# A change to a kernel

A Trainium2 kernel in raw Bass. Each change is traced through the code before it is run; then its result is given, and at the end why.

## The inputs

From the reference program:

~~~python
D_MODEL = 1024
BATCH = 1
SEQ = 256
DEPTH = 1
CONV_WIDTH = 512
CONV_K = 3
N_HEADS = 8
HEAD_DIM = 64
V_DIM = 2 * HEAD_DIM
ATTN_QK = N_HEADS * 2 * HEAD_DIM
ATTN_V = N_HEADS * V_DIM
Q_BLOCK = 128
N_BUCKETS = 32
MAX_DISTANCE = 128
N_EXPERTS = 32
TOP_K = 4
D_EXPERT = D_MODEL
SWIGLU_ALPHA = 1.702
SWIGLU_LIMIT = 7.0
MOE_BLOCK = 256
D_IN = 3 * CONV_WIDTH + 2 * ATTN_QK + ATTN_V + 2 * D_MODEL
EPS = 1e-6
kernel_name = "hybrid_conv_diffattn_moe_adaln_block"
_drawn_inputs = setup_inputs
def setup_inputs(seed: int = 0) -> dict:
    key = jax.random.key(seed)
    ks = jax.random.split(key, 32)
    f32 = jnp.float32
    L = DEPTH
    def nrm(k, shape, scale):
        return jax.random.normal(k, shape, f32) * scale
    return {
        'x': nrm(ks[0], (BATCH, SEQ, D_MODEL), 1.0),
        'c': nrm(ks[1], (BATCH, D_MODEL), 1.0),
        'w_ada': nrm(ks[2], (L, D_MODEL, 6 * D_MODEL), 0.5 * D_MODEL ** -0.5),
        'b_ada': nrm(ks[3], (L, 6 * D_MODEL), 0.02),
        'norm1_g': 1.0 + nrm(ks[4], (L, D_MODEL), 0.02),
        'norm2_g': 1.0 + nrm(ks[5], (L, D_MODEL), 0.02),
        'w_in': nrm(ks[6], (L, D_MODEL, D_IN), D_MODEL ** -0.5),
        'conv_w': nrm(ks[7], (L, CONV_K, CONV_WIDTH), CONV_K ** -0.5),
        'conv_b': nrm(ks[8], (L, CONV_WIDTH), 0.02),
        'w_out_conv': nrm(ks[9], (L, CONV_WIDTH, D_MODEL), CONV_WIDTH ** -0.5),
        'lambda_q1': nrm(ks[10], (L, HEAD_DIM), 0.1),
        'lambda_k1': nrm(ks[11], (L, HEAD_DIM), 0.1),
        'lambda_q2': nrm(ks[12], (L, HEAD_DIM), 0.1),
        'lambda_k2': nrm(ks[13], (L, HEAD_DIM), 0.1),
        'subln_g': 1.0 + nrm(ks[14], (L, V_DIM), 0.02),
        'w_o_attn': nrm(ks[15], (L, ATTN_V, D_MODEL), ATTN_V ** -0.5),
        'w_merge': nrm(ks[16], (L, D_MODEL, D_MODEL), D_MODEL ** -0.5),
        'w_router': nrm(ks[17], (L, D_MODEL, N_EXPERTS), D_MODEL ** -0.5),
        'b_router': nrm(ks[18], (L, N_EXPERTS), 0.01),
        'w_gate_up': nrm(ks[19], (L, N_EXPERTS, D_MODEL, 2 * D_EXPERT), D_MODEL ** -0.5),
        'b_gate_up': nrm(ks[20], (L, N_EXPERTS, 2 * D_EXPERT), 0.02),
        'w_down': nrm(ks[21], (L, N_EXPERTS, D_EXPERT, D_MODEL), D_EXPERT ** -0.5),
        'b_down': nrm(ks[22], (L, N_EXPERTS, D_MODEL), 0.02),
        'rel_bias_table': nrm(ks[23], (N_BUCKETS, N_HEADS), 0.5),
        'normf_g': 1.0 + nrm(ks[24], (D_MODEL,), 0.02),
    }
def setup_inputs(seed=0):
    import zlib
    import numpy as np
    out = dict(_drawn_inputs(seed))
    spreads = {}
    factors = {'norm1_g': 4.313,
     'norm2_g': 27.712,
     'conv_b': 57.152,
     'lambda_q1': 200.0,
     'lambda_q2': 200.0,
     'subln_g': 179.748,
     'b_router': 56.64,
     'b_gate_up': 64.0,
     'b_down': 200.0,
     'normf_g': 24.77,
     'lambda_k2': 6.813,
     'rel_bias_table': 7.046}
    for name, (base, spread) in spreads.items():
        noise = np.random.default_rng([zlib.crc32(name.encode()), seed]).standard_normal(out[name].shape)
        drawn = base * np.exp(spread * noise) if base else spread * noise
        out[name] = __import__('jax').numpy.asarray(drawn.astype(out[name].dtype))
    for name, factor in factors.items():
        out[name] = (out[name] * factor).astype(out[name].dtype)
    return out
~~~

## The kernel

This version passes the check below. Parts that the changes do not touch are left out, as marked.

~~~python
import math
from contextlib import ExitStack
import numpy as np
import concourse.bass as bass
from concourse import mybir
F32 = mybir.dt.float32
F32R = mybir.dt.float32r
I32 = mybir.dt.int32
ALU = mybir.AluOpType
ACT = mybir.ActivationFunctionType
AX = mybir.AxisListType.X
P = 128
D = 1024
S = 256
KD = D // P
T = S // P
CONV = 512
KC = CONV // P
H = 8
HD = 64
VD = 2 * HD
NB = 32
MAX_DISTANCE = 128
E = 32
TOPK = 4
F = 1024
CAP = 64
LIMIT = 7.0
ALPHA = 1.702
EPS = 1e-6
LAM_INIT = 0.8 - 0.6 * math.exp(-0.3 * 0)
MASKED = -3.0e38
TAKEN = 3.0e38
SLOT = 2048
NSLOT = 12
UP_SLOTS = 8
TWICE = 6
ROUNDS = -(-S // CAP)
CATCH_UP = 8
LAST_PARTS = [(0, 0, 4), (1, 0, 5), (0, 1, 2), (1, 1, 7)]
V_G1, V_G2, V_CB, V_CW, V_SUB, V_C = 0, 8, 16, 20, 32, 33
NVEC = 41
M_SH1, M_SC1, M_SH2, M_SC2 = 0, 8, 24, 32
C_ID, C_TRI, C_ONE, C_IOTA, C_THR, C_PAIR, C_FLIP = 0, 128, 256, 384, 448, 452, 454
NCONST = 454 + 128
NSMALL = 1300
Q0, K0, V0, Q1, K1, V1, CB, CC, CU, GA0, GA1, GB0, GB1, OC0, OC1, WO0, WO1, MG0, MG1 = range(19)
PANEL_COL = {CB: 0, CC: 512, CU: 1024, Q0: 1536, Q1: 2048, K0: 2560, K1: 3072, V0: 3584, V1: 4096,
             GA0: 4608, GA1: 5120, GB0: 5632, GB1: 6144}
CHUNKS = [(p, j) for j in range(2) for p in (Q0, K0, V0)]
CHUNKS += [(p, j) for p in range(Q1, 19) for j in range(1 if p in (OC0, OC1) else 2)]
CHUNK_NO = {pj: n for n, pj in enumerate(CHUNKS)}
LAST_CHUNK = {p: CHUNK_NO[(p, 0 if p in (OC0, OC1) else 1)] for p in range(19)}
ADA_FROM = 3
STREAM = [("w", n) for n in range(ADA_FROM)]
_ada = [("ada", b, k) for b in (1, 2) for k in range(KD)]
for _n in range(ADA_FROM, len(CHUNKS)):
    STREAM.append(("w", _n))
    if _ada:
        STREAM.append(_ada.pop(0))
STAGE, WIDE, WIDE_UNTIL = 3, 5, 16
BUFFER, BEFORE, USES = {}, {}, {}
_last = {}
_uses = {b: 0 for b in range(WIDE)}
_wide = True
for _n in range(len(STREAM)):
    _wide = _wide and not (STREAM[_n][0] == "w" and STREAM[_n][1] > WIDE_UNTIL)
    _b = min(range(WIDE if _wide else STAGE), key=lambda b: _last.get(b, -1))
    BEFORE[_n] = _last.get(_b)
    _last[_b] = _n
    _uses[_b] += 1
    BUFFER[_n], USES[_n] = _b, _uses[_b]
FLIP_AFTER = 6
STAGE_ORDER = sorted(range(STAGE), key=lambda b: _last[b])
STAGE_LAST = [STREAM[_last[b]][1] for b in STAGE_ORDER]
AFTER = {7: [("att", 0)], 8: [("att", 1)], 9: [("att", 2)], 10: [("att", 3)], 11: [("att", 4)], 12: [("att", 5)],
         13: [("att", 6)], 14: [("att", 7)], 15: [("att", 8)], 16: [("att", 9)], 17: [("att", 10)],
         19: [("modt", 0)], 20: [("modt", 1)], 21: [("modt", 2)], 22: [("modt", 3)]}
CONV_TAPS, CONV_HI, CONV_LO, ROUTER_WEIGHTS, ROUTER_BIAS, BDOWN_SCALED = (18, 19, 20), 23, 24, 23, 25, 27
EARLY = {8: 0, 11: 1, 20: 2, 28: 3, 32: 4, 33: 5}
class Steps:
    def __init__(self, eng, sem):
        self.eng, self.sem, self.n, self.base = eng, sem, 0, None
    def value(self):
        return self.n if self.base is None else self.base + self.n
    def done(self, ins):
        self.n += 1
        return ins.then_inc(self.sem, 1)
    def wait(self):
        self.eng.wait_ge(self.sem, self.value())
def dap(ap, offset, dims):
    return bass.AP(tensor=ap.tensor, offset=ap.offset + offset, ap=dims)
def block_kernel(nc, x, c, w_ada, b_ada, norm1_g, norm2_g, w_in, conv_w, conv_b, w_out_conv,
                 lambda_q1, lambda_k1, lambda_q2, lambda_k2, subln_g, w_o_attn, w_merge,
                 w_router, b_router, w_gate_up, b_gate_up, w_down, b_down, rel_bias_table, normf_g,
                 consts, buckets, out):
    with ExitStack() as ctx:
        base = [(nc.sbuf_base + 31) // 32 * 32]
        def region(cols):
            cols = -(-cols // 8) * 8
            base[0] += 4 * cols
            return base[0] - 4 * cols
        def at(name, offset, cols, dt=F32):
            return nc.alloc_sbuf_tensor_at(name, [P, cols], dt, offset=offset)
        def sb(name, cols):
            return at(name, region(cols), cols)
        def sem(name):
            return ctx.enter_context(nc.semaphore(name))
        x_sb = sb("x_sb", T * D)[:, :].rearrange("p (t n) -> p t n", t=T)
        o_xn = region(2048)
        r_xn = at("r_xn", o_xn, 2048)
        o_ht = region(2048)
        r_ht = at("r_ht", o_ht, 2048)
        r_q = sb("r_q", 2048)
        o_k = region(2048)
        r_k = at("r_k", o_k, 2048)
        r_v = sb("r_v", 2048)
        o_bias = region(2048)
        r_bias = at("r_bias", o_bias, 2048)
        o_gb = region(2048)
        r_gb = at("r_gb", o_gb, 2048)
        r_work = sb("r_work", 2756)
        r_cu = sb("r_cu", 1544)
        cst = sb("cst", NCONST - 128)
        small = sb("small", NSMALL)
        o_gate, o_oh, o_ol, o_conv, o_bp = region(4096), region(2048), region(2048), region(2048), region(2048)
        o_stage = [region(SLOT) for _ in range(STAGE)]
        o_w = [region(SLOT) for _ in range(4)]
        o_hh, o_hl = region(2048), region(2048)
        assert base[0] <= nc.sbuf_usable_end
        r_gate = at("r_gate", o_gate, 4096)
        r_conv = at("r_conv", o_conv, 2048)
        stage = [at(f"stage{n}", o, SLOT) for n, o in enumerate([*o_stage, o_gate, o_gate + 8192])]
        w_hi = [at(f"w_hi{n}", o_w[2 * n], SLOT, F32R)[:, :].rearrange("p (k n) -> p k n", k=4) for n in range(2)]
        w_lo = [at(f"w_lo{n}", o_w[2 * n + 1], SLOT, F32R)[:, :].rearrange("p (k n) -> p k n", k=4) for n in range(2)]
        x_hi = at("x_hi", o_hh, 2048, F32R)[:, :].rearrange("p (k n) -> p k n", k=KD)
        x_lo = at("x_lo", o_hl, 2048, F32R)[:, :].rearrange("p (k n) -> p k n", k=KD)
        o_hi = at("o_hi", o_oh, 2048, F32R)[:, :].rearrange("p (k n) -> p k n", k=KD)
        o_lo = at("o_lo", o_ol, 2048, F32R)[:, :].rearrange("p (k n) -> p k n", k=KD)
        b_parts = at("b_parts", o_bp, 2048, F32R)
        b_hi = b_parts[:, 0:1024].rearrange("p (k n) -> p k n", k=KC)
        b_lo = b_parts[:, 1024:2048].rearrange("p (k n) -> p k n", k=KC)
        r_bada = at("r_bada", o_bp, 2048)
        ada_first = [at(f"ada_first{n}", o, SLOT)
                     for n, o in enumerate([o_oh, o_ol, o_k, o_gb, o_bias, o_oh, o_ol, o_k])]
        order = [o_xn, o_ht, o_bias, o_conv, o_bp, o_gate, o_oh, o_ol, o_gate + 8192,
                 *(o_stage[b] for b in STAGE_ORDER), *o_w, o_hh, o_hl]
        expert = [at(f"expert{n}", o, SLOT) for n, o in enumerate(order)]
        xn = r_xn[:, :].rearrange("p (t n) -> p t n", t=T)
        hT = r_ht[:, :].rearrange("p (k n) -> p k n", k=KD)
        qT = r_q[:, :].rearrange("p (k n) -> p k n", k=H)
        mT = r_q[:, :].rearrange("p (k n) -> p k n", k=KD)
        h_sb = r_q[:, :].rearrange("p (k n) -> p k n", k=KD)
        acc = r_q[:, :].rearrange("p (t n) -> p t n", t=T)
        kT = r_k[:, :].rearrange("p (k n) -> p k n", k=H)
        bgu = r_k[:, :]
        x1T = r_v[:, :].rearrange("p (k n) -> p k n", k=KD)
        v_sb = r_v[:, :].rearrange("p (t n) -> p t n", t=T)
        hankel = r_gb[:, :].rearrange("p (h n) -> p h n", h=H)
        glu, lin, sig, act_sb = (r_v[:, 512 * n:512 * n + 512] for n in range(4))
        bias_t = r_bias[:, :].rearrange("p (h n) -> p h n", h=H)
        ga = r_gate[:, 0:2048].rearrange("p (k n) -> p k n", k=KD)
        gb = r_gate[:, 2048:4096].rearrange("p (k n) -> p k n", k=KD)
        bada = r_bada[:, :].rearrange("p (b n) -> p b n", b=4)
        mod = [bada[:, b, :] for b in range(4)]
        bT = r_conv[:, 0:1024].rearrange("p (k n) -> p k n", k=KC)
        cT = r_conv[:, 1024:2048].rearrange("p (k n) -> p k n", k=KC)
        cu = r_cu[:, 0:1032].rearrange("p (k n) -> p k n", k=KC)
        flip = r_conv[:, 0:128]
        hot = r_conv[0:NB, 128:512]
        g_sb = r_conv[0:H, 512:896]
        rows = r_conv[0:NVEC, 896:1024]
        cs32 = r_cu[:, 1288:1544].rearrange("p (k n) -> p k n", k=KD)
        lam_rows = r_conv[0:1, 1280:1536].rearrange("p (a n) -> p a n", a=4)
        table = r_conv[0:NB, 1536:1544]
        lam_s = r_conv[0:1, 1544:1552]
        csig = r_conv[:, 1552:1560]
        nfb = r_gb[:, 0:D]
        g1b, g2b = r_gb[:, 0:D], r_gb[:, D:2 * D]
        logit = r_work[:, 0:768].rearrange("p (m n) -> p m n", m=2)
        attn = r_work[:, 768:1152]
        pT = r_work[:, 1152:1536]
        o_n = r_work[:, 1536:1792].rearrange("p (t n) -> p t n", t=T)
        junk = r_work[:, 1792:2048]
        xg = r_work[:, 0:512].rearrange("p (k n) -> p k n", k=KD)
        g_rows = r_cu[:, 512:1024]
        y2 = r_work[:, 512:1536]
        st = r_work[:, 1536:1792]
        wp = r_work[:, 1792:2048].rearrange("p (t n) -> p t n", t=T)
        g_hot = r_work[:, 2048:2176].rearrange("p (t n) -> p t n", t=T)
        sel = r_work[:, 2176:2240]
        aT = r_work[:, 2240:2752].rearrange("p (c n) -> p c n", c=4)
        ident = cst[:, C_ID:C_ID + 128]
        tri = cst[:, C_TRI:C_TRI + 128]
        ones = cst[:, C_ONE:C_ONE + 128]
        iota = cst[:, C_IOTA:C_IOTA + CAP]
        pair_sum = cst[:, C_PAIR:C_PAIR + 2]
        thr = cst[:, C_THR:C_THR + ROUNDS - 1]
        used_small = [0]
        def piece(n):
            used_small[0] += n
            assert used_small[0] <= NSMALL
            return small[:, used_small[0] - n:used_small[0]]
        vecT = piece(NVEC)
        modT = piece(48)
        a1 = piece(KD)
        a2 = piece(KD)
        wr = piece(KD * E).rearrange("p (k n) -> p k n", k=KD)
        wra = piece(KD * E).rearrange("p (k n) -> p k n", k=KD)
        wsh = piece(E)
        brb = piece(E)
        stat = piece(8)
        padded, minus_half = piece(2), piece(2)
        neg_max = piece(4)
        sums = piece(4)
        inv = piece(4)
        nlam = piece(1)
        sub = piece(1)
        oss = piece(2)
        ors = piece(2)
        lg = [piece(E + TOPK) for _ in range(T)]
        top = piece(8 * T).rearrange("p (t n) -> p t n", t=T)
        rep = piece(8 * T).rearrange("p (t n) -> p t n", t=T)
        left = piece((E + TOPK) * T).rearrange("p (t n) -> p t n", t=T)
        mask = piece(E * T).rearrange("p (t n) -> p t n", t=T)
        ex = piece(E * T).rearrange("p (t n) -> p t n", t=T)
        comb = piece(E * T).rearrange("p (t n) -> p t n", t=T)
        posm = piece(E * T).rearrange("p (t n) -> p t n", t=T)
        ntop = piece(T)
        wsum = piece(T)
        cntm = piece(1)
        over = piece(4)
        last_f = piece(1)
        scrap = piece(3)
        junk2 = r_cu[:, 0:512]
        last_pair = at("last_pair", region(8), 1, I32)
        ps = ctx.enter_context(nc.psum_tensor("ps", [P, 8, 512], F32))
        scratch = nc.dram_tensor("bias_rows", (H, 384), F32, kind="Internal").ap()
        first_landed = [sem(f"first{n}_landed") for n in range(KD)]
        stage_landed = [sem(f"stage{n}_landed") for n in range(WIDE)]
        slot_landed = [sem(f"slot{n}_landed") for n in range(NSLOT + TWICE)]
        ada_used, up_used, down_used = sem("ada_used"), sem("up_used"), sem("down_used")
        x_landed, rows_landed, ada_b_landed = sem("x_landed"), sem("rows_landed"), sem("ada_b_landed")
        ada_rest_landed = sem("ada_rest_landed")
        bada_cleared = sem("bada_cleared")
        bias_in, bias_out, bias_back = sem("bias_in"), sem("bias_out"), sem("bias_back")
        wr_landed, late_landed, nf_landed = sem("wr_landed"), sem("late_landed"), sem("nf_landed")
        vec_turned, vec_ready = sem("vec_turned"), sem("vec_ready")
        c_ready, lam_landed, lam_exp, lam_ready, lam_out = (sem("c_ready"), sem("lam_landed"), sem("lam_exp"),
                                                          sem("lam_ready"), sem("lam_out"))
        csig_ready = sem("csig_ready")
        g_made, g_ready, flip_done, flip_read, bias_whole = (sem("g_made"), sem("g_ready"), sem("flip_done"),
                                                             sem("flip_read"), sem("bias_whole"))
        sumsq, xn_ready, x_turned = sem("sumsq"), sem("xn_ready"), sem("x_turned")
        xT_act, xT_dve = sem("xT_act"), sem("xT_dve")
        mod_ready, mod_turned, modT_ready = sem("mod_ready"), sem("mod_turned"), sem("modT_ready")
        gate_rows, gates_ready, a1_ready = sem("gate_rows"), sem("gates_ready"), sem("a1_ready")
        half_done, hi_ready, lo_ready = sem("half_done"), sem("hi_ready"), sem("lo_ready")
        h_hi_ready, h_lo_ready, conv_hi, conv_lo = sem("h_hi_ready"), sem("h_lo_ready"), sem("conv_hi"), sem("conv_lo")
        oT_hi, m_ready, m_hi, m_lo = sem("oT_hi"), sem("m_ready"), sem("m_hi"), sem("m_lo")
        bank_free = [sem("bank0_free"), sem("bank1_free")]
        scores_done, scores_read, exp_done, attn_ready = (sem("scores_done"), sem("scores_read"),
                                                          sem("exp_done"), sem("attn_ready"))
        attn_turned, pT_ready, pv_done, osq_done, o_ready, o_turned, oT_ready = (
            sem("attn_turned"), sem("pT_ready"), sem("pv_done"), sem("osq_done"), sem("o_ready"),
            sem("o_turned"), sem("oT_ready"))
        conv_ready, x1_ready, x1_sumsq = sem("conv_ready"), sem("x1_ready"), sem("x1_sumsq")
        x1T_dve = sem("x1T_dve")
        x1_turned, x1T_ready, bias_r_done, bias_r_ready, wra_ready = (
            sem("x1_turned"), sem("x1T_ready"), sem("bias_r_done"), sem("bias_r_ready"),
            sem("wra_ready"))
        logits_done, lg_ready, ex_ready, mask_ready, pos_done, comb_ready, routed = (
            sem("logits_done"), sem("lg_ready"), sem("ex_ready"), sem("mask_ready"), sem("pos_done"),
# ... lines 274 to 290 left out
        def slot(j, parity):
            return NSLOT + j if j < TWICE and parity else j
        def wait_slot(eng, j, m, parity):
            eng.wait_ge(slot_landed[slot(j, parity)], 16 * m + 16 if j < TWICE else 16 * (2 * m + parity) + 16)
        def front_chunk(n):
            return stage[BUFFER[n]], stage_landed[BUFFER[n]], 16 * USES[n]
        def wait_chunk(eng, what):
            _, landed, value = front_chunk(STREAM.index(what))
            eng.wait_ge(landed, value)
        def wait_front_used(eng, what):
            if what[0] == "ada":
                eng.wait_ge(ada_used, KD * what[1] + what[2] + 1)
            else:
                eng.wait_ge(lo_ready, what[1] + 1)
        def wait_product(eng, p, h):
            eng.wait_ge(half_done, 2 * LAST_CHUNK[p] + h + 1)
        def panel_bank(p, h):
            return 2 * p + h if p in (Q0, K0, V0) else h
        def wait_evacuated(eng, p, h):
            eng.wait_ge(bank_free[h], p + 1)
# ... lines 311 to 313 left out
        def front_source(what):
            if what[0] == "ada":
                _, b, k = what
                return w_ada[0, P * k:P * k + P, SLOT * b:SLOT * b + SLOT]
            p, j = CHUNKS[what[1]]
            if p in PANEL_COL:
                w, col = win, PANEL_COL[p]
            else:
                w = {OC0: w_out_conv, OC1: w_out_conv, WO0: w_o_attn, WO1: w_o_attn, MG0: w_merge, MG1: w_merge}[p]
                w, col = w[0].rearrange("(k p) n -> p k n", p=P), 512 * (p in (OC1, WO1, MG1))
            return w[:, 4 * j:4 * j + 4, col:col + 512]
# ... lines 325 to 327 left out
            def load_slot(j, e, parity):
                n = slot(j, parity)
                if j < UP_SLOTS:
                    sp.dma_start(expert[n][:, :], w_gate_up[0, e, P * j:P * j + P, :]).then_inc(slot_landed[n], 16)
                else:
                    d = (j - UP_SLOTS) * 2 * P
                    src = w_down[0, e, d:d + 2 * P, :].rearrange("(k p) n -> p k n", p=P)
                    sp.dma_start(expert[n][:, :].rearrange("p (k n) -> p k n", k=2), src).then_inc(slot_landed[n], 16)
# ... lines 336 to 398 left out
            def rest_of_next(i, parity):
                for j in range(TWICE, NSLOT):
                    if j < UP_SLOTS:
                        sp.wait_ge(up_used, UP_SLOTS * i + (j + 1))
                    else:
                        sp.wait_ge(down_used, 4 * i + (j - UP_SLOTS + 1))
                    load_slot(j, (i + 1) % E, 1 - parity)
            def first_of_second(i, parity):
                for j in range(TWICE):
                    sp.wait_ge(up_used, UP_SLOTS * i + (j + 1))
                    load_slot(j, (i + 2) % E, parity)
# ... lines 410 to 426 left out
            def root(dst, src, n, t=0):
                w = slice(t, t + src.shape[1])
                own.done(nc.gpsimd.tensor_scalar(padded[:, w], src, 1.0 / n, EPS, ALU.mult, ALU.add))
                own.wait()
                return nc.gpsimd.tensor_tensor(dst, padded[:, w], minus_half[:, w], ALU.pow)
            def root_of_halves(t):
                own.done(nc.gpsimd.tensor_tensor(stat[:, 4 + t:5 + t], stat[:, 4 + t:5 + t], stat[:, 6 + t:7 + t],
                                                 ALU.add))
                own.wait()
                return root(stat[:, 2 + t:3 + t], stat[:, 4 + t:5 + t], D, t)
# ... lines 437 to 465 left out
        def _(pe):
# ... lines 467 to 479 left out
            def ada_chunk(b, k):
                if k == 0:
                    pe.wait_ge(mod_ready, b + 1)
                wait_chunk(pe, ("ada", b, k))
                buf = front_chunk(STREAM.index(("ada", b, k)))[0]
                for g in range(4):
                    m = pe.matmul(ps[32 * g:32 * g + 32, 6, :], cs32[:, k, :], buf[:, 512 * g:512 * g + 512],
                                  start=(k == 0), stop=(k == KD - 1))
                m.then_inc(ada_used, 1)
            def ada_first_chunk(half, c):
                if c == 0 and half == 0:
                    pe.wait_ge(c_ready, 1)
                    pe.wait_ge(g_ready, 1)
                elif c == 0:
                    pe.wait_ge(mod_ready, 1)
                pe.wait_ge(first_landed[4 * half + c], 32)
                for r in range(4):
                    m = pe.matmul(ps[32 * r:32 * r + 32, 6, :], cs32[:, 2 * c + r // 2, :],
                                  ada_first[4 * half + c][:, 512 * r:512 * r + 512], start=(c == 0), stop=(c == 3))
                m.then_inc(ada_used, 1)
            def mod_turn(b):
                for j in range(4):
                    row = mod[b][:, j * P:j * P + P]
                    if b < 2:
                        m = pe.matmul(ps[:, 7, 2 * j:2 * j + 2], row, pair_sum, start=True, stop=True)
                    else:
                        m = pe.transpose(ps[:, 7, j * P:j * P + P], row, ident)
                m.then_inc(mod_turned, 1)
# ... lines 508 to 617 left out
            def turn_x1(half, t):
                pe.wait_ge(x1_ready, 2 * half + t + 1)
                for k in range(4):
                    mm = pe.transpose(ps[:, 2 + 2 * t + half, k * P:k * P + P],
                                      x_sb[:, t, 512 * half + k * P:512 * half + k * P + P], ident)
                mm.then_inc(x1_turned, 1)
            def route(half, t):
                if half and t:
                    pe.wait_ge(x1T_dve, 1)
                else:
                    pe.wait_ge(x1T_ready, 2 * half + t + 1)
                for k in range(4 * half, 4 * half + 4):
                    mm = pe.matmul(ps[:, 6 + t, 0:E], x1T[:, k, t * P:t * P + P], wra[:, k, :],
                                   start=(k == 0), stop=(k == KD - 1))
                if half:
                    mm.then_inc(logits_done, 1)
            for n in range(len(CHUNKS)):
# ... lines 635 to 640 left out
                product(n)
                if n == FLIP_AFTER:
                    wait_evacuated(pe, V0, 0)
                    wait_evacuated(pe, V0, 1)
# ... lines 645 to 667 left out
            def gate_up_bias(i):
                pe.wait_ge(gu_free, i + 1)
                pe.wait_ge(sel_ready, i + 1)
                for j in range(2):
                    for g in range(2):
                        col = 1024 * g + 512 * j
                        pe.matmul(ps[CAP * g:CAP * g + CAP, j, :], sel, bgu[:, col:col + 512],
                                  start=True, stop=False)
# ... lines 676 to 683 left out
            def gather():
                for t in range(T):
                    for half in range(2):
                        mm = pe.matmul(ps[CAP * half:CAP * half + CAP, 2, :], g_hot[:, t, :],
                                       x_sb[:, t, 512 * half:512 * half + 512], start=(t == 0), stop=(t == T - 1))
                mm.then_inc(gathered, 1)
            def turn_gathered(i):
                pe.wait_ge(gathered_read, i + 1)
                for q in range(4):
                    mm = pe.transpose(ps[:, 2, q * P:q * P + P], g_rows[:, q * P:q * P + P], ident)
                mm.then_inc(gather_done, 1)
# ... lines 695 to 701 left out
            def scatter(m):
                pe.wait_ge(st_ready, m + 1)
                pe.wait_ge(y_ready, 2 * m + 1)
                pe.wait_ge(acc_ready, m + 1)
                for t in range(T):
                    for half in range(2):
                        mm = pe.matmul(ps[:, 4 + 2 * t + half, :], st[:, t * P:t * P + P],
                                       y2[:, 512 * half:512 * half + 512], start=True, stop=True)
                    mm.then_inc(scatter_done, 1)
# ... lines 711 to 775 left out
        def _(act):
# ... lines 777 to 797 left out
            def h_parts(half):
                act.wait_ge(a1_ready, half + 1)
                act.wait_ge(xT_act, 2)
                act.wait_ge(xT_dve, 2)
                for k in range(4 * half, 4 * half + 4):
                    ins = act.activation(x_hi[:, k, :], hT[:, k, :], ACT.Identity, scale=a1[:, k:k + 1],
                                         bias=modT[:, M_SH1 + k:M_SH1 + k + 1])
                ins.then_inc(h_hi_ready, 1)
            def split(n):
                wait_chunk(act, ("w", n))
                if n >= 2:
                    act.wait_ge(half_done, 2 * (n - 2) + 2)
                src = front_chunk(STREAM.index(("w", n)))[0][:, :].rearrange("p (k n) -> p k n", k=4)
                act.activation(w_hi[n % 2], src, ACT.Copy).then_inc(hi_ready, 1)
# ... lines 812 to 870 left out
            for n, (p, j) in enumerate(CHUNKS):
# ... lines 872 to 876 left out
                if n == 1:
                    h_parts(1)
                if n == FLIP_AFTER:
                    for b in range(4):
                        act.wait_ge(flip_done, b + 1)
# ... lines 882 to 917 left out
            def read_gathered(i):
                act.wait_ge(gathered, i + 1)
                act.activation(g_rows, ps[:, 2, :], ACT.Copy).then_inc(gathered_read, 1)
# ... lines 921 to 924 left out
            def pair(m, last):
                for p in range(2):
                    i = 2 * m + p
                    act.wait_ge(glu_ready, i + 1)
                    act.activation(sig, glu, ACT.Sigmoid, scale=ALPHA).then_inc(sig_ready, 1)
                    if not (last and p == 1):
                        read_gathered(i + 1)
                    act.wait_ge(act_turned, i + 1)
                    act.activation(aT, ps[:, 3, :].rearrange("p (c n) -> p c n", c=4), ACT.Copy).then_inc(aT_ready, 1)
# ... lines 934 to 945 left out
            def normalise(dst, src, r):
                return v.tensor_scalar(dst, src, r, None, ALU.mult)
# ... lines 948 to 974 left out
            def mod_rows(b):
                v.wait_ge(ada_used, 4 * (b + 1) if b < 2 else KD * b)
                v.wait_ge(ada_b_landed, 32)
                if b >= 2:
                    v.wait_ge(ada_rest_landed, 64)
                v.tensor_tensor(mod[b], ps[:, 6, :], bada[:, b, :], ALU.add).then_inc(mod_ready, 1)
            def mod_cols(b):
                v.wait_ge(mod_turned, b + 1)
                if b < 2:
                    dst = modT[:, 0:16].rearrange("p (g h j) -> p g h j", g=2, h=2)[:, :, b, :]
                    src = ps[:, 7, 0:8].rearrange("p (j g) -> p g j", g=2)
                else:
                    dst = modT[:, 16 * (b - 1):16 * b].rearrange("p (g j) -> p g j", g=4)
                    src = ps[:, 7, :].rearrange("p (j g r) -> p g j r", j=4, r=32)[:, :, :, 0]
                v.tensor_copy(dst, src).then_inc(modT_ready, 1)
            def scale1(half):
                v.wait_ge(modT_ready, half + 1)
                ks = slice(4 * half, 4 * half + 4)
                v.scalar_tensor_tensor(out=a1[:, ks], in0=modT[:, M_SC1 + 4 * half:M_SC1 + 4 * half + 4], scalar=1.0,
                                       in1=vecT[:, V_G1 + 4 * half:V_G1 + 4 * half + 4],
                                       op0=ALU.add, op1=ALU.mult).then_inc(a1_ready, 1)
                v.wait_ge(a1_ready, half + 1)
            def h_parts(half):
                v.wait_ge(xT_act, 2)
                v.wait_ge(xT_dve, 2)
                for k in range(4 * half, 4 * half + 4):
                    own.done(v.tensor_scalar(h_sb[:, k, :], hT[:, k, :], a1[:, k:k + 1],
                                             modT[:, M_SH1 + k:M_SH1 + k + 1], ALU.mult, ALU.add))
                own.wait()
                v.wait_ge(h_hi_ready, half + 1)
                ks = slice(4 * half, 4 * half + 4)
                v.tensor_tensor(x_lo[:, ks, :], h_sb[:, ks, :], x_hi[:, ks, :], ALU.subtract).then_inc(h_lo_ready, 1)
            def split(n):
                v.wait_ge(hi_ready, n + 1)
                src = front_chunk(STREAM.index(("w", n)))[0][:, :].rearrange("p (k n) -> p k n", k=4)
                v.tensor_tensor(w_lo[n % 2], src, w_hi[n % 2], ALU.subtract).then_inc(lo_ready, 1)
# ... lines 1011 to 1056 left out
            def mod_step(n):
                if n < 2:
                    mod_cols(n + 2)
                    return
                v.wait_ge(gate_rows, n - 1)
                v.tensor_copy((g1b if n == 2 else g2b).rearrange("p (b n) -> p b n", b=2),
                              ps[:, 6:8, :]).then_inc(gates_ready, 1)
            def router_weights():
                v.wait_ge(modT_ready, 4)
                own.done(v.scalar_tensor_tensor(out=a2, in0=modT[:, M_SC2:M_SC2 + KD], scalar=1.0,
                                                in1=vecT[:, V_G2:V_G2 + KD], op0=ALU.add, op1=ALU.mult))
                own.wait()
                v.wait_ge(wr_landed, 32)
                own.done(v.tensor_tensor(wra, wr, modT[:, M_SH2:M_SH2 + KD].unsqueeze(2).broadcast_to([P, KD, E]),
                                         ALU.mult))
                own.wait()
                own.done(v.tensor_reduce(wsh, wra.rearrange("p k n -> p n k"), AX, ALU.add))
                own.wait()
                v.tensor_tensor(wra, wr, a2.unsqueeze(2).broadcast_to([P, KD, E]), ALU.mult).then_inc(wra_ready, 1)
            def conv_u(h):
                if h == 0:
                    own.done(v.memset(cu[:, :, 0:2], 0.0))
                wait_product(v, CU, h)
                wait_evacuated(v, CC, 0)
                wait_evacuated(v, CC, 1)
                v.tensor_tensor(cu[:, 2 * h:2 * h + 2, 2:2 + S], ps[:, h, :].rearrange("p (b n) -> p b n", b=2),
                                cT[:, 2 * h:2 * h + 2, :], ALU.mult).then_inc(bank_free[h], 1)
# ... lines 1084 to 1096 left out
            def merge_a(p, h):
                q = 2 * (p == OC1) + h
                wait_product(v, p, h)
                v.tensor_tensor(mT[:, 2 * q:2 * q + 2, :], ps[:, h, :].rearrange("p (b n) -> p b n", b=2),
                                ga[:, 2 * q:2 * q + 2, :], ALU.mult).then_inc(bank_free[h], 1)
            def merge_b(p, h):
                q = 2 * (p == WO1) + h
                wait_product(v, p, h)
                g = gb[:, 2 * q:2 * q + 2, :]
                v.tensor_tensor(g, ps[:, h, :].rearrange("p (b n) -> p b n", b=2), g, ALU.mult).then_inc(bank_free[h], 1)
                wait_evacuated(v, p, h)
                v.tensor_tensor(mT[:, 2 * q:2 * q + 2, :], mT[:, 2 * q:2 * q + 2, :], g, ALU.add).then_inc(m_ready, 1)
            def merged_lo(q):
                v.wait_ge(m_hi, q + 1)
                v.tensor_tensor(x_lo[:, 2 * q:2 * q + 2, :], mT[:, 2 * q:2 * q + 2, :], x_hi[:, 2 * q:2 * q + 2, :],
                                ALU.subtract).then_inc(m_lo, 1)
            def residual(half, t):
                n, cols = 2 * half + t, slice(512 * half, 512 * half + 512)
                p = (MG0, MG1)[half]
                tmp = r_cu[:, 512:1024] if n % 2 else r_cu[:, 1032:1544]
                wait_product(v, p, t)
                v.tensor_tensor(tmp, ps[:, t, :], g1b[:, cols], ALU.mult).then_inc(bank_free[t], 1)
                wait_evacuated(v, p, t)
                v.tensor_tensor(x_sb[:, t, cols], x_sb[:, t, cols], tmp, ALU.add).then_inc(x1_ready, 1)
# ... lines 1121 to 1129 left out
                def split_next():
                    if n + 2 < len(CHUNKS):
                        split(n + 2)
# ... lines 1133 to 1181 left out
            def select(e):
                src = ident[:, bass.ds(e, 1)] if not isinstance(e, int) else ident[:, e:e + 1]
                v.tensor_copy(sel, src.broadcast_to([P, CAP])).then_inc(sel_ready, 1)
# ... lines 1185 to 1220 left out
            def gather_hot(e):
                for t in range(T):
                    ins = v.tensor_scalar(g_hot[:, t, :], iota, posm[:, t, bass.ds(e, 1)] if not isinstance(e, int)
                                          else posm[:, t, e:e + 1], stat[:, 2 + t:3 + t], ALU.is_equal, ALU.mult)
                ins.then_inc(hot_ready, 1)
            def tokens_in():
                def per_chunk(cols, qs):
                    return cols.rearrange("p (h q) -> p q h", h=2)[:, qs, :].unsqueeze(3).broadcast_to([P, 2, 2, CAP])
                dst = xg.rearrange("p (q h) n -> p q h n", h=2)
                src = ps[:, 2, :].rearrange("p (q h n) -> p q h n", q=4, h=2)
                for qs in (slice(0, 2), slice(2, 4)):
                    own.done(v.tensor_tensor(dst[:, qs], src[:, qs], per_chunk(a2, qs), ALU.mult))
                    own.wait()
                    v.tensor_tensor(dst[:, qs], dst[:, qs], per_chunk(modT[:, M_SH2:M_SH2 + KD], qs),
                                    ALU.add).then_inc(xg_ready, 1)
# ... lines 1236 to 1255 left out
            def accumulate(m):
                for t in range(T):
                    v.wait_ge(scatter_done, 2 * m + t + 1)
                    ins = v.tensor_tensor(acc[:, t, :], acc[:, t, :],
                                          ps[:, 4 + 2 * t:6 + 2 * t, :].rearrange("p b n -> p (b n)"), ALU.add)
                ins.then_inc(acc_ready, 1)
# ... lines 1262 to 1326 left out
def distance_bucket(dist):
    exact = NB // 2
    d = np.maximum(dist, 1).astype(np.float32)
    large = exact + (np.log(d / np.float32(exact)) / np.float32(math.log(MAX_DISTANCE / exact))
                     * np.float32(NB - exact)).astype(np.int32)
    return np.where(dist < exact, dist, np.minimum(large, NB - 1))
# ... lines 1333 to 1345 left out
_INS = ["x", "c", "w_ada", "b_ada", "norm1_g", "norm2_g", "w_in", "conv_w", "conv_b", "w_out_conv",
        "lambda_q1", "lambda_k1", "lambda_q2", "lambda_k2", "subln_g", "w_o_attn", "w_merge",
        "w_router", "b_router", "w_gate_up", "b_gate_up", "w_down", "b_down", "rel_bias_table", "normf_g"]
def kernel(**inputs):
# ... lines 1350 to 1355 left out
    for name, a in given.items():
        arrays[f"in_{name}"] = a
        args.append(nc.dram_tensor(f"in_{name}", a.shape, mybir.dt.from_np(a.dtype), kind="ExternalInput").ap())
    args.append(nc.dram_tensor("out_0", (1, S, D), F32, kind="ExternalOutput").ap())
# ... lines 1360 to 1363 left out
~~~

## The check

Each version is built for the chip and then run in the instruction-level simulator with its race detector on. The run must end, and the outputs must be finite and agree with the reference within bounds. A version can fail by a data race, a semaphore race, a deadlock, NaN or inf, wrong values, a read of memory that it has not written, or a refusal by the build. The simulator fills memory that was never written with NaN and refuses most reads of bytes that still belong to an earlier tile.

## Change 1, to the kernel above

~~~diff
--- before.py
+++ after.py
@@ -70,7 +70,7 @@
     _last[_b] = _n
     _uses[_b] += 1
     BUFFER[_n], USES[_n] = _b, _uses[_b]
-FLIP_AFTER = 6
+FLIP_AFTER = 4
 STAGE_ORDER = sorted(range(STAGE), key=lambda b: _last[b])
 STAGE_LAST = [STREAM[_last[b]][1] for b in STAGE_ORDER]
 AFTER = {7: [("att", 0)], 8: [("att", 1)], 9: [("att", 2)], 10: [("att", 3)], 11: [("att", 4)], 12: [("att", 5)],
~~~

### Trace

1. The diff has one hunk. `FLIP_AFTER = 6` becomes `FLIP_AFTER = 4`. The constant is read in the PE loop (`if n == FLIP_AFTER:` after `product(n)`) and in the ACT loop (`if n == FLIP_AFTER:` followed by `act.wait_ge(flip_done, b + 1)`). It touches the position of the flip work and the semaphores `bank_free[0]`, `bank_free[1]` and `flip_done`. No buffer, address or shape changes. `BUFFER`, `BEFORE` and `USES` are computed without it.

2. The chunk numbers come from `CHUNKS = [(p, j) for j in range(2) for p in (Q0, K0, V0)]`. By hand: 0 = (Q0,0), 1 = (K0,0), 2 = (V0,0), 3 = (Q0,1), 4 = (K0,1), 5 = (V0,1). The second list begins with 6 = (Q1,0), then 7 = (Q1,1), and ends with the chunks of MG1 (panel 18). `LAST_CHUNK` gives Q0: 3, K0: 4, V0: 5. So the old point lay after the last V0 chunk, and the new point lies one chunk before it.

3. The PE stream, in issue order for the first trips, is `product(0)`, `product(1)`, `product(2)`, `product(3)`, `product(4)`. Then at n = 4 come `wait_evacuated(pe, V0, 0)` and `wait_evacuated(pe, V0, 1)`. V0 is 2, and the helper is `eng.wait_ge(bank_free[h], p + 1)`, so both waits ask for the value 3. Only after them can PE reach `product(5)`. A wait in one engine's instruction stream holds back every later instruction of that engine; the Trainium skill's big-picture page says that each engine has its own instruction stream and meets the others only through semaphores. The pull-ahead of weight loads described for TensorE does not execute a later matmul.

4. Question: can `bank_free[h]` reach 3 before `product(5)`? The rule for a finished panel is `wait_product`: `eng.wait_ge(half_done, 2 * LAST_CHUNK[p] + h + 1)`. For V0 this is 2 * 5 + 0 + 1 = 11 for half 0 and 12 for half 1. After `product(0)` to `product(4)`, two halves each, `half_done` stands at 10. This is the scale that `split` also uses: `half_done >= 2 * (n - 2) + 2` means that chunk n - 2 is complete, for instance 2 for n = 2. The value 11 therefore needs the first half of chunk 5, which PE has not issued.

5. Question: could another instruction supply the third increment? The printed users fix the scale at one increment per panel per half. `conv_u`, `merge_a`, `merge_b` and `residual` each do `.then_inc(bank_free[h], 1)` once after `wait_product`. `merge_b` and `residual` then wait for exactly `p + 1`, which for MG1 is 19 after 19 panels. An extra early increment would put every later value off by one. Before V0 only Q0 and K0 contribute, so the reachable value is 2. The body of the first evacuations is left out; the printed targets still require V0's increment to be the third, after V0's product.

6. Question: could ACT or DVE break the circle without PE? For n = 5 ACT runs `split(5)`, which needs `half_done >= 2 * 3 + 2 = 8`, already met. DVE makes `w_lo` for chunk 5 after `hi_ready >= 6`. Both can prepare the weights of chunk 5, but neither increments `half_done` for that chunk. The V0 evacuation stays at 10 against 11.

7. The ACT side follows. At n = 4 it waits `flip_done` from 1 to 4. The flip matmuls stand behind PE's blocked waits, so `flip_done` does not rise. This is a second blocked engine, caused by the first; its exact position among the evacuations is left out and does not alter the circle.

8. The old placement gives the contrast. After `product(6)` PE has issued both halves of chunk 5, so `half_done` can reach 12 and more, V0 can be evacuated, and `bank_free[h] >= 3` can be met. Nothing of that kind is available at n = 4.

9. Other faults were considered. A flip that starts earlier might meet V0's open accumulation or another bank's reader, but PE never passes the waits that stand before it, so no such access is reached. No operand becomes illegal, since no instruction form changes.

10. Weighing: the circle is PE waiting for V0's evacuation, V0's evacuation waiting for `half_done` 11 or 12, and that increment waiting behind PE's own wait. It holds on every schedule and precedes any memory consequence. The forecast is a deadlock.

Verdict before the run: it deadlocks (chance of passing: 2 in 100).

### Result

The version deadlocked.

~~~text
DeadlockException: Deadlock detected!
simulate(): machine quiescent with 13 timeline(s) still parked — deadlock:
  Core 0: ACT waits for PE, PE waits for ACT.
  The program has branches, so an instruction said to be still to come may never run.
  Core 0: ACT is stuck at I-3507 (Activation, kernel.py:882): flip_done (Sem155) is 0 and must be >= 1. PE I-1210 (Matmult, kernel.py:647) would add 1, but comes 1 instruction after I-1209, where PE is stuck; 3 more instructions would add to it.
  Core 0: PE is stuck at I-1209 (EventSemaphore, just before kernel.py:647): bank0_free (Sem180) is 2 and must be >= 3. ACT I-3515 (Activation, kernel.py:826) would add 1, but comes 4 instructions after I-35
~~~

## Trying a fix

Steps 3 to 7 found this circle: PE I-1209 sees bank0_free at 2 of 3, ACT I-3507 sees flip_done at 0. The cut message puts V0's evacuation, I-3515, after that wait. Point 5 follows chunk (V0,1) and stays earlier than 6.

~~~diff
--- before.py
+++ after.py
@@ -71,5 +71,5 @@
     _uses[_b] += 1
     BUFFER[_n], USES[_n] = _b, _uses[_b]
-FLIP_AFTER = 4
+FLIP_AFTER = 5
 STAGE_ORDER = sorted(range(STAGE), key=lambda b: _last[b])
 STAGE_LAST = [STREAM[_last[b]][1] for b in STAGE_ORDER]
~~~

After product(5), half_done can reach 12, so V0's evacuation no longer needs a matmul behind PE's wait. The risk is ACT: its V0 evacuation must precede the flip_done waits of trip 5, and that order is left out. The message places I-3515 four instructions after a cut number; if that is I-3507, only the remaining flip reads lie between, so the evacuation likely opens trip 5. Buffers and semaphore counts stay unchanged. Chance of passing: 85 in 100.

The patched version passed the check.

The run confirms that point 5 lets both engines past the flip; it was not run on a chip. The patch cures the fault and gives up one of the two chunks gained. "Steps 3 to 7 found this circle" is too wide: they found one through `half_done`, while the message shows PE and ACT waiting for each other. The forecast guessed at ACT's left-out order; passing fits it.

## Why change 1 failed

The deciding rule comes from the code: an instruction behind a blocked wait on the same stream cannot satisfy that wait, and neither can another engine's instruction that can run only after it. Before the change, `product(5)` and very likely ACT's V0 evacuations preceded the flip waits; ACT's lines are left out. The debugging page of the Trainium skill lists unsatisfiable semaphore waits as a hang cause, so a chip would be expected to hang too (not run).

The trace in hindsight. The forecast of a deadlock was right. Steps 3 and 4 decided it. Step 5's reachable value 2 is confirmed by the message. Step 7 is false where it says ACT's block is "caused by the first": it is mutual, because the missing increment is ACT's own and sits behind its `flip_done` wait. Step 7's remark that ACT's position "does not alter the circle" holds only for the circle through `half_done`; the reported circle exists because V0's evacuation comes after ACT's `flip_done` wait. Step 10 names a circle through `half_done` that the message does not report. Step 6's "stays at 10 against 11" is not what held V0's evacuation in the run, since ACT was stuck before reaching it. Step 6's claim that both engines "can prepare the weights of chunk 5" rests on the left-out order of ACT's loop, and the run does not settle it. Step 4's use of `wait_product` for V0 rests on the left-out evacuation code. The patched version passes, which fits both circles and does not tell them apart.

To carry over. When a constant moves a cross-engine wait within a loop of products, find the last product that the awaited evacuation needs and check that the product engine issues it before its wait. Then check that, on its own engine, the evacuation does not stand behind a wait that only work after the first wait can satisfy.
